# Point at which the constants, masks and dt weights are loaded during the memory key/value projection

A Trainium2 kernel in Tile, reviewed for correctness before it was run.

## The reference

~~~python
import math
import jax, jax.numpy as jnp
from jax import lax
import numpy as np
D_MODEL = 1024
BATCH = 1
SEQ = 1024
DEPTH = 1
DEC_BATCH = 8
DEC_SEQ = 4
PAST_LEN = 8192
PAGE_SIZE = 128
D_MIX = 2 * D_MODEL
POOL_WIDTH = D_MIX // 4
POOL_WINDOWS = (2, 4, 8, 16)
POOL_GROUPS = len(POOL_WINDOWS)
POOL_GDIM = POOL_WIDTH // POOL_GROUPS
POOL_BUF = max(POOL_WINDOWS) - 1
SSD_WIDTH = D_MIX // 2
SSD_HEAD_DIM = 64
SSD_HEADS = SSD_WIDTH // SSD_HEAD_DIM
SSD_GROUPS = 2
SSD_HPG = SSD_HEADS // SSD_GROUPS
SSD_STATE = 128
SSD_CHUNK = 128
SSD_GN = SSD_GROUPS * SSD_STATE
SSD_CONV_DIM = SSD_WIDTH + 2 * SSD_GN
CONV_WIDTH = 4
LRU_WIDTH = D_MIX // 4
LRU_HEADS = 8
LRU_HDIM = LRU_WIDTH // LRU_HEADS
LRU_C = 8.0
N_MEM = 256
MEM_HEADS = 4
MEM_HDIM = D_MODEL // MEM_HEADS
D_FF = -(-8 * D_MODEL // (3 * 256)) * 256
EPS = 1e-6
OFF_POOL = 0
OFF_Z = OFF_POOL + POOL_WIDTH
OFF_XBC = OFF_Z + SSD_WIDTH
OFF_DT = OFF_XBC + SSD_CONV_DIM
OFF_GATE = OFF_DT + SSD_HEADS
OFF_LRU = OFF_GATE + LRU_WIDTH
N_IN = OFF_LRU + LRU_WIDTH
kernel_name = "hybrid_pool_ssd_rglru_memxattn_step"
F32 = jnp.float32
def rmsnorm(x, g):
    xf = x.astype(F32)
    var = jnp.mean(xf * xf, axis=-1, keepdims=True)
    return (xf * lax.rsqrt(var + EPS) * g.astype(F32)).astype(x.dtype)
def causal_dwconv(x, buf, w, b):
    L = x.shape[1]
    xp = jnp.concatenate([buf.astype(x.dtype), x], axis=1)
    y = b
    for k in range(CONV_WIDTH):
        y = y + w[k] * xp[:, k:k + L]
    return y, xp[:, -(CONV_WIDTH - 1):]
def pool_mixer(u, buf, pos0, w_grp, scale):
    B, L, _ = u.shape
    up = jnp.concatenate([buf.astype(u.dtype), u], axis=1).astype(F32)
    cs = jnp.pad(jnp.cumsum(up, axis=1), ((0, 0), (1, 0), (0, 0)))
    end = cs[:, POOL_BUF + 1:]
    pos = pos0 + jnp.arange(L)
    outs = []
    for g, w in enumerate(POOL_WINDOWS):
        sl = slice(g * POOL_GDIM, (g + 1) * POOL_GDIM)
        start = cs[:, POOL_BUF + 1 - w:POOL_BUF + 1 - w + L, sl]
        cnt = jnp.minimum(pos + 1, w).astype(F32)[None, :, None]
        outs.append((end[..., sl] - start) / cnt)
    pooled = jnp.concatenate(outs, axis=-1) - up[:, POOL_BUF:]
    pooled = pooled.reshape(B, L, POOL_GROUPS, POOL_GDIM)
    y = jnp.einsum('blgc,gcd->blgd', pooled, w_grp.astype(F32)).reshape(B, L, POOL_WIDTH)
    y = y * scale.astype(F32)
    return y.astype(u.dtype), up[:, -POOL_BUF:].astype(u.dtype)
def ssd_mixer(z, xbc, dt_raw, conv_buf, h0, conv_w, conv_b, dt_bias, a_log, d_skip, norm_g):
    B, L, _ = z.shape
    G, K, P, N = SSD_GROUPS, SSD_HPG, SSD_HEAD_DIM, SSD_STATE
    xbc, new_conv = causal_dwconv(xbc, conv_buf, conv_w, conv_b)
    xbc = jax.nn.silu(xbc).astype(F32)
    xs = xbc[..., :SSD_WIDTH].reshape(B, L, G, K, P)
    Bm = xbc[..., SSD_WIDTH:SSD_WIDTH + SSD_GN].reshape(B, L, G, N)
    Cm = xbc[..., SSD_WIDTH + SSD_GN:].reshape(B, L, G, N)
    dt = jax.nn.softplus(dt_raw.astype(F32) + dt_bias.astype(F32)).reshape(B, L, G, K)
    A = -jnp.exp(a_log.astype(F32)).reshape(G, K)
    Q = min(SSD_CHUNK, L)
    nC = -(-L // Q)
    pad = nC * Q - L
    def chunk(t):
        t = jnp.pad(t, ((0, 0), (0, pad)) + ((0, 0),) * (t.ndim - 2))
        return t.reshape((B, nC, Q) + t.shape[2:])
    xs, Bm, Cm, dt = chunk(xs), chunk(Bm), chunk(Cm), chunk(dt)
    acs = jnp.cumsum(dt * A, axis=2)
    xdt = xs * dt[..., None]
    acs_t = jnp.einsum('bcqgk->bcgkq', acs)
    seg = acs_t[..., :, None] - acs_t[..., None, :]
    mask = jnp.tril(jnp.ones((Q, Q), dtype=bool))
    Lmat = jnp.where(mask, jnp.exp(jnp.where(mask, seg, 0.0)), 0.0)
    CB = jnp.einsum('bclgn,bcsgn->bcgls', Cm, Bm)
    y_diag = jnp.einsum('bcgls,bcgkls,bcsgkp->bclgkp', CB, Lmat, xdt)
    decay_st = jnp.exp(acs[:, :, -1:] - acs)
    states = jnp.einsum('bcsgn,bcsgk,bcsgkp->bcgkpn', Bm, decay_st, xdt)
    chunk_decay = jnp.exp(acs[:, :, -1])
    def step(h, inp):
        st, dec = inp
        return h * dec[..., None, None] + st, h
    h_init = h0.astype(F32).reshape(B, G, K, P, N)
    hT, starts = lax.scan(step, h_init, (jnp.moveaxis(states, 1, 0), jnp.moveaxis(chunk_decay, 1, 0)))
    starts = jnp.moveaxis(starts, 0, 1)
    y_off = jnp.einsum('bclgn,bcgkpn,bclgk->bclgkp', Cm, starts, jnp.exp(acs))
    y = y_diag + y_off + xs * d_skip.astype(F32).reshape(G, K)[..., None]
    y = y.reshape(B, nC * Q, SSD_WIDTH)[:, :L]
    y = rmsnorm(y * jax.nn.silu(z.astype(F32)), norm_g)
    return y.astype(z.dtype), new_conv, hT.reshape(B, SSD_HEADS, P, N).astype(z.dtype)
def rglru_mixer(gate_in, xr, conv_buf, h0, pos0, conv_w, conv_b, wa, ba, wx, bx, lam):
    B, L, _ = xr.shape
    xc, new_conv = causal_dwconv(xr, conv_buf, conv_w, conv_b)
    xf = xc.astype(F32)
    xh = xf.reshape(B, L, LRU_HEADS, LRU_HDIM)
    r = jax.nn.sigmoid(jnp.einsum('blhi,hij->blhj', xh, wa.astype(F32)) + ba.astype(F32)).reshape(B, L, LRU_WIDTH)
    i = jax.nn.sigmoid(jnp.einsum('blhi,hij->blhj', xh, wx.astype(F32)) + bx.astype(F32)).reshape(B, L, LRU_WIDTH)
    log_a = -LRU_C * r * jax.nn.softplus(-lam.astype(F32))
    a = jnp.exp(log_a)
    pos = pos0 + jnp.arange(L)
    mult = jnp.where((pos == 0)[None, :, None], 1.0, jnp.sqrt(-jnp.expm1(2.0 * log_a)))
    b_in = mult * i * xf
    b_in = b_in.at[:, 0].add(a[:, 0] * h0.astype(F32))
    def comb(lhs, rhs):
        a1, b1 = lhs
        a2, b2 = rhs
        return a1 * a2, a2 * b1 + b2
    _, h = lax.associative_scan(comb, (a, b_in), axis=1)
    y = h * jax.nn.gelu(gate_in.astype(F32))
    return y.astype(xr.dtype), new_conv, h[:, -1].astype(xr.dtype)
def mem_attention(u, k, v, wq, wo):
    B, L, _ = u.shape
    q = (u @ wq).reshape(B, L, MEM_HEADS, MEM_HDIM)
    s = jnp.einsum('blhd,bmhd->bhlm', q, k).astype(F32) * (MEM_HDIM ** -0.5)
    p = jax.nn.softmax(s, axis=-1).astype(v.dtype)
    o = jnp.einsum('bhlm,bmhd->blhd', p, v).reshape(B, L, D_MODEL)
    return o @ wo
def run_trunk(x, pos0, pool_s, sconv_s, ssd_s, lconv_s, lru_s, mem_k, mem_v, W):
    h = x
    n_pool, n_sconv, n_ssd, n_lconv, n_lru = [], [], [], [], []
    for l in range(DEPTH):
        u = rmsnorm(h, W['norm_mix'][l])
        proj = jnp.einsum('bld,de->ble', u, W['w_in'][l])
        ya, s1 = pool_mixer(proj[..., OFF_POOL:OFF_Z], pool_s[l], pos0, W['pool_w'][l], W['pool_scale'][l])
        yb, s2, s3 = ssd_mixer(proj[..., OFF_Z:OFF_XBC], proj[..., OFF_XBC:OFF_DT], proj[..., OFF_DT:OFF_GATE],
                               sconv_s[l], ssd_s[l], W['ssd_conv_w'][l], W['ssd_conv_b'][l], W['ssd_dt_bias'][l],
                               W['ssd_a_log'][l], W['ssd_d'][l], W['ssd_norm'][l])
        yc, s4, s5 = rglru_mixer(proj[..., OFF_GATE:OFF_LRU], proj[..., OFF_LRU:N_IN], lconv_s[l], lru_s[l], pos0,
                                 W['lru_conv_w'][l], W['lru_conv_b'][l], W['lru_wa'][l], W['lru_ba'][l],
                                 W['lru_wx'][l], W['lru_bx'][l], W['lru_lambda'][l])
        h = h + jnp.concatenate([ya, yb, yc], axis=-1) @ W['w_out'][l]
        h = h + mem_attention(rmsnorm(h, W['norm_mem'][l]), mem_k[l], mem_v[l], W['w_mem_q'][l], W['w_mem_o'][l])
        u = rmsnorm(h, W['norm_ffn'][l])
        h = h + (jax.nn.silu(u @ W['w_ffn_gate'][l]) * (u @ W['w_ffn_up'][l])) @ W['w_ffn_down'][l]
        n_pool.append(s1); n_sconv.append(s2); n_ssd.append(s3); n_lconv.append(s4); n_lru.append(s5)
    y = rmsnorm(h, W['norm_final'])
    return (y, jnp.stack(n_pool), jnp.stack(n_sconv), jnp.stack(n_ssd), jnp.stack(n_lconv), jnp.stack(n_lru))
def setup_inputs(seed: int = 0) -> dict:
    key = jax.random.key(seed)
    ks = iter(jax.random.split(key, 64))
    def nrm(shape, scale=1.0):
        return jax.random.normal(next(ks), shape, F32) * scale
    def gain(shape):
        return 1.0 + nrm(shape, 0.02)
    dt0 = jnp.exp(jax.random.uniform(next(ks), (DEPTH, SSD_HEADS), F32, math.log(1e-3), math.log(1e-1)))
    base = jax.random.uniform(next(ks), (DEPTH, LRU_WIDTH), F32, 0.9, 0.999) ** (1.0 / LRU_C)
    return {
        "x_prompt": nrm((BATCH, SEQ, D_MODEL)),
        "x_sample": nrm((DEC_BATCH, DEC_SEQ, D_MODEL)),
        "mem_prompt": nrm((BATCH, N_MEM, D_MODEL)),
        "state_pool": nrm((DEPTH, DEC_BATCH, POOL_BUF, POOL_WIDTH)),
        "state_ssd_conv": nrm((DEPTH, DEC_BATCH, CONV_WIDTH - 1, SSD_CONV_DIM)),
        "state_ssd": nrm((DEPTH, DEC_BATCH, SSD_HEADS, SSD_HEAD_DIM, SSD_STATE), 0.1),
        "state_lru_conv": nrm((DEPTH, DEC_BATCH, CONV_WIDTH - 1, LRU_WIDTH)),
        "state_lru": nrm((DEPTH, DEC_BATCH, LRU_WIDTH)),
        "cache_mem_k": nrm((DEPTH, DEC_BATCH, N_MEM, MEM_HEADS, MEM_HDIM)),
        "cache_mem_v": nrm((DEPTH, DEC_BATCH, N_MEM, MEM_HEADS, MEM_HDIM)),
        "norm_mix": gain((DEPTH, D_MODEL)),
        "w_in": nrm((DEPTH, D_MODEL, N_IN), D_MODEL ** -0.5),
        "pool_w": nrm((DEPTH, POOL_GROUPS, POOL_GDIM, POOL_GDIM), POOL_GDIM ** -0.5),
        "pool_scale": gain((DEPTH, POOL_WIDTH)),
        "ssd_conv_w": nrm((DEPTH, CONV_WIDTH, SSD_CONV_DIM), CONV_WIDTH ** -0.5),
        "ssd_conv_b": nrm((DEPTH, SSD_CONV_DIM), 0.01),
        "ssd_dt_bias": dt0 + jnp.log(-jnp.expm1(-dt0)),
        "ssd_a_log": jnp.log(jax.random.uniform(next(ks), (DEPTH, SSD_HEADS), F32, 1.0, 16.0)),
        "ssd_d": gain((DEPTH, SSD_HEADS)),
        "ssd_norm": gain((DEPTH, SSD_WIDTH)),
        "lru_conv_w": nrm((DEPTH, CONV_WIDTH, LRU_WIDTH), CONV_WIDTH ** -0.5),
        "lru_conv_b": nrm((DEPTH, LRU_WIDTH), 0.01),
        "lru_wa": nrm((DEPTH, LRU_HEADS, LRU_HDIM, LRU_HDIM), LRU_HDIM ** -0.5),
        "lru_ba": nrm((DEPTH, LRU_HEADS, LRU_HDIM), 0.01),
        "lru_wx": nrm((DEPTH, LRU_HEADS, LRU_HDIM, LRU_HDIM), LRU_HDIM ** -0.5),
        "lru_bx": nrm((DEPTH, LRU_HEADS, LRU_HDIM), 0.01),
        "lru_lambda": jnp.log(base / (1.0 - base)),
        "w_out": nrm((DEPTH, D_MIX, D_MODEL), D_MIX ** -0.5),
        "norm_mem": gain((DEPTH, D_MODEL)),
        "w_mem_q": nrm((DEPTH, D_MODEL, D_MODEL), D_MODEL ** -0.5),
        "w_mem_k": nrm((DEPTH, D_MODEL, D_MODEL), D_MODEL ** -0.5),
        "w_mem_v": nrm((DEPTH, D_MODEL, D_MODEL), D_MODEL ** -0.5),
        "w_mem_o": nrm((DEPTH, D_MODEL, D_MODEL), D_MODEL ** -0.5),
        "norm_ffn": gain((DEPTH, D_MODEL)),
        "w_ffn_gate": nrm((DEPTH, D_MODEL, D_FF), D_MODEL ** -0.5),
        "w_ffn_up": nrm((DEPTH, D_MODEL, D_FF), D_MODEL ** -0.5),
        "w_ffn_down": nrm((DEPTH, D_FF, D_MODEL), D_FF ** -0.5),
        "norm_final": gain((D_MODEL,)),
    }
def reference(x_prompt, x_sample, mem_prompt, state_pool, state_ssd_conv, state_ssd, state_lru_conv, state_lru,
              cache_mem_k, cache_mem_v, norm_mix, w_in, pool_w, pool_scale, ssd_conv_w, ssd_conv_b, ssd_dt_bias,
              ssd_a_log, ssd_d, ssd_norm, lru_conv_w, lru_conv_b, lru_wa, lru_ba, lru_wx, lru_bx, lru_lambda,
              w_out, norm_mem, w_mem_q, w_mem_k, w_mem_v, w_mem_o, norm_ffn, w_ffn_gate, w_ffn_up, w_ffn_down,
              norm_final):
    W = dict(norm_mix=norm_mix, w_in=w_in, pool_w=pool_w, pool_scale=pool_scale, ssd_conv_w=ssd_conv_w,
             ssd_conv_b=ssd_conv_b, ssd_dt_bias=ssd_dt_bias, ssd_a_log=ssd_a_log, ssd_d=ssd_d, ssd_norm=ssd_norm,
             lru_conv_w=lru_conv_w, lru_conv_b=lru_conv_b, lru_wa=lru_wa, lru_ba=lru_ba, lru_wx=lru_wx,
             lru_bx=lru_bx, lru_lambda=lru_lambda, w_out=w_out, norm_mem=norm_mem, w_mem_q=w_mem_q,
             w_mem_o=w_mem_o, norm_ffn=norm_ffn, w_ffn_gate=w_ffn_gate, w_ffn_up=w_ffn_up,
             w_ffn_down=w_ffn_down, norm_final=norm_final)
    dt = x_prompt.dtype
    p_mem_k = jnp.einsum('bmd,lde->lbme', mem_prompt, w_mem_k).reshape(DEPTH, BATCH, N_MEM, MEM_HEADS, MEM_HDIM)
    p_mem_v = jnp.einsum('bmd,lde->lbme', mem_prompt, w_mem_v).reshape(DEPTH, BATCH, N_MEM, MEM_HEADS, MEM_HDIM)
    z_pool = jnp.zeros((DEPTH, BATCH, POOL_BUF, POOL_WIDTH), dt)
    z_sconv = jnp.zeros((DEPTH, BATCH, CONV_WIDTH - 1, SSD_CONV_DIM), dt)
    z_ssd = jnp.zeros((DEPTH, BATCH, SSD_HEADS, SSD_HEAD_DIM, SSD_STATE), dt)
    z_lconv = jnp.zeros((DEPTH, BATCH, CONV_WIDTH - 1, LRU_WIDTH), dt)
    z_lru = jnp.zeros((DEPTH, BATCH, LRU_WIDTH), dt)
    y_prompt, p_pool, p_sconv, p_ssd, p_lconv, p_lru = run_trunk(
        x_prompt, 0, z_pool, z_sconv, z_ssd, z_lconv, z_lru, p_mem_k, p_mem_v, W)
    y_sample, s_pool, s_sconv, s_ssd, s_lconv, s_lru = run_trunk(
        x_sample, PAST_LEN, state_pool, state_ssd_conv, state_ssd, state_lru_conv, state_lru,
        cache_mem_k, cache_mem_v, W)
    return (y_prompt, y_sample, p_pool, p_sconv, p_ssd, p_lconv, p_lru, p_mem_k, p_mem_v,
            s_pool, s_sconv, s_ssd, s_lconv, s_lru)
_first_inputs = setup_inputs
def setup_inputs(seed=0):
    import zlib
    import numpy as np
    out = dict(_first_inputs(seed))
    spreads = {}
    factors = {'pool_scale': 8.0,
     'ssd_conv_b': 3.544,
     'ssd_d': 7.522,
     'ssd_norm': 4.805,
     'lru_ba': 8.0,
     'lru_bx': 8.0,
     'norm_mem': 8.0,
     'norm_ffn': 4.798,
     'norm_final': 2.726}
    for name, (base, spread) in spreads.items():
        noise = np.random.default_rng([zlib.crc32(name.encode()), seed]).standard_normal(out[name].shape)
        drawn = base * np.exp(spread * noise) if base else spread * noise
        out[name] = __import__('jax').numpy.asarray(drawn.astype(out[name].dtype))
    for name, factor in factors.items():
        out[name] = (out[name] * factor).astype(out[name].dtype)
    return out
_narrow_inputs = setup_inputs
def setup_inputs(seed=0):
    out = dict(_narrow_inputs(seed))
    wider = {'pool_scale': 3.07, 'ssd_d': 3.74, 'norm_mem': 4.81, 'norm_final': 3.06}
    for name, times in wider.items():
        mean = out[name].mean()
        out[name] = (mean + times * (out[name] - mean)).astype(out[name].dtype)
    return out
_drawn_inputs = setup_inputs
def setup_inputs(seed=0):
    import zlib
    import numpy as np
    out = dict(_drawn_inputs(seed))
    spreads = {}
    factors = {}
    for name, (base, spread) in spreads.items():
        noise = np.random.default_rng([zlib.crc32(name.encode()), seed]).standard_normal(out[name].shape)
        drawn = base * np.exp(spread * noise) if base else spread * noise
        out[name] = __import__('jax').numpy.asarray(drawn.astype(out[name].dtype))
    for name, factor in factors.items():
        out[name] = (out[name] * factor).astype(out[name].dtype)
    return out
~~~

## The kernel before

This version read memory that it had not written, or went out of bounds:

~~~text
RuntimeError: Attempt to read data for sbuf tensor msk_72 (id: 7) accessed memory that's uninitialized
~~~

Parts that the change does not touch are left out, as marked.

~~~python
import heapq
import itertools
from contextlib import ExitStack
import concourse.bass as bass
import concourse.tile as tile
from concourse import mybir
from concourse._compat import with_exitstack
F32 = mybir.dt.float32
F32R = mybir.dt.float32r
AF = mybir.ActivationFunctionType
OP = mybir.AluOpType
PSUM = bass.MemoryType.PSUM
P = 128
SEQ, NB, NS = 1024, 8, 4
ST = NB * NS
T = SEQ + ST
CW = 352
NCH = 3
LASTP = SEQ - 2 * CW
DM = 1024
KD = DM // P
FF = 2816
FT = FF // P
NG, GK = 3, 3
F0 = NG * GK * 2
NB8 = ("B11", "B12", "B21", "B22", "T1", "T2", "T3", "T4")
LAST = ((0, 384), (384, 768), (768, T))
POOL_WINDOWS = (2, 4, 8, 16)
EPS = 1e-6
NCK = SEQ // P
CY = 15 + CW
TH = T // 2
HB = TH // 2
# ... lines 34 to 41 left out
COFF, NCONST = _offsets()
MOFF = dict(tri=(0, 128), ident=(128, 256), tris=(256, 352), blk=(352, 448), bsel=(448, 456))
NMASK = 456
# ... lines 45 to 48 left out
NSMALL = _at
@with_exitstack
def hybrid_step(ctx, tc, xT, memT, consts_d, masks_d, wbd_d, poolw_d, spool_d, w_kv, w_xbc, w_dt, w_lg, w_pool, w_z, h0_d,
# ... lines 52 to 55 left out
    cp = ctx.enter_context(tc.tile_pool(name="cp", bufs=1))
    wp = ctx.enter_context(tc.tile_pool(name="wp", bufs=2))
    sl = ctx.enter_context(tc.tile_pool(name="sl", bufs=28))
    ps_ = ExitStack()
    ps = ps_.enter_context(tc.tile_pool(name="ps", bufs=4, space=PSUM))
    dr = ctx.enter_context(tc.tile_pool(name="dr", bufs=1, space=bass.MemoryType.DRAM))
# ... lines 62 to 66 left out
    def slot(dt=F32, name="s"):
        return sl.tile([P, T], dt, tag="slot", name=nm(name))
# ... lines 69 to 83 left out
    def mmps():
        return ps.tile([P, CW], F32, tag="mm", name=nm("mm"), bufs=3)
    def smps(shape=(P, 512), name="sm"):
        return ps.tile(list(shape), F32, tag="sm", name=nm(name), bufs=sm_bufs)
    def load_split(src, n, second):
        hi = wp.tile([P, n], F32R, tag="whi", name=nm("whi"), bufs=2, padded_shape=[P, 1024])
        lo = wp.tile([P, n], F32R, tag="wlo", name=nm("wlo"), bufs=2, padded_shape=[P, 1024])
        split_into(src, n, hi, lo, second)
        return hi, lo
    def split_into(src, n, hi, lo, second=nc.vector):
        for a in range(0, n, 512):
            b = min(a + 512, n)
            raw = wp.tile([P, b - a], F32, tag="wraw", name=nm("wraw"), bufs=3, padded_shape=[P, 512])
# ... lines 97 to 121 left out
            xh, xl = xs[k]
            nc.tensor.matmul(out, whi[:, a:b], xh[:, cols], start=k == 0, stop=False)
            nc.tensor.matmul(out, whi[:, a:b], xl[:, cols], start=False, stop=False)
            nc.tensor.matmul(out, wlo[:, a:b], xh[:, cols], start=False, stop=k == kk - 1)
            if k == kk // 2 - 1:
                tick()
        tick()
    def ch(c):
        return slice(c * CW, (c + 1) * CW)
    cst = cp.tile([P, NCONST], F32, name="cst")
    msk = cp.tile([P, NMASK], F32, name="msk")
    ones = cp.tile([P, P], F32, name="ones")
    nc.vector.memset(ones, 1.0)
    def cc(name, i=None, n=1):
        a, b = COFF[name]
        return cst[:, a:b] if i is None else cst[:, a + i:a + i + n]
    def mk(name):
        a, b = MOFF[name]
        return msk[:, a:b]
    ident = mk("ident")
    tri = mk("tri")
    tris = mk("tris")[:ST]
    sp = ctx.enter_context(tc.tile_pool(name="sp", bufs=2))
    def newton(r, v, q):
        nc.scalar.activation(q, v, AF.Sqrt)
        nc.vector.reciprocal(r, q)
        nc.vector.tensor_tensor(q, r, r, op=OP.mult)
        nc.vector.tensor_tensor(q, q, v, op=OP.mult)
        nc.vector.tensor_scalar(q, q, -0.5, 1.5, op0=OP.mult, op1=OP.add)
        nc.vector.tensor_tensor(r, r, q, op=OP.mult)
    ready = [True] * NCH
    def rstd(c, acc, rbc, n0=0, n1=2):
        ready[c] = False
        yield n0
        pv = smps(name="pv")
        w = (P, P, CW - 2 * P)
        for t in range(3):
            nc.tensor.matmul(pv[:w[t], t:t + 1], acc[:, t * P:t * P + w[t]], ones[:, :1], start=True, stop=True)
        v = sp.tile([P, 3], F32, tag="nv", name=nm("nv"))
        r = sp.tile([P, 3], F32, tag="nr", name=nm("nr"))
        q = sp.tile([P, 3], F32, tag="nq", name=nm("nq"))
        nc.gpsimd.memset(v, 1.0)
        nc.vector.tensor_scalar(v[:, :2], pv[:, :2], 1.0 / DM, EPS, op0=OP.mult, op1=OP.add)
        nc.vector.tensor_scalar(v[:w[2], 2:], pv[:w[2], 2:3], 1.0 / DM, EPS, op0=OP.mult, op1=OP.add)
        newton(r, v, q)
        yield n1
        pb = smps(name="pb")
        for t in range(3):
            nc.tensor.transpose(pb[:, t * P:t * P + w[t]], r[:w[t], t:t + 1].to_broadcast([w[t], P]), ident[:w[t], :w[t]])
        nc.scalar.activation(rbc[:, ch(c)], pb[:, :CW], AF.Copy)
        ready[c] = True
    def scaled(c, fn):
        while not ready[c]:
            yield 1
        fn()
    def square_into(acc, src, first, tmp, eng=nc.gpsimd):
        if first:
            nc.scalar.activation(acc, src, AF.Square)
        else:
            nc.scalar.activation(tmp, src, AF.Square)
            eng.tensor_tensor(acc, acc, tmp, op=OP.add)
    def upair(hi, lo, src, gname, m, cols):
        nc.scalar.activation(hi[:, cols], src, AF.Copy, scale=cc(gname, m))
        nc.vector.scalar_tensor_tensor(lo[:, cols], src, cc(gname, m), hi[:, cols].bitcast(F32), op0=OP.mult, op1=OP.subtract)
    ya_dram = dr.tile([P, 8, T], F32, name="ya_dram")
    acs_dram = dr.tile([P, P], F32, name="acs_dram")
    h_dram = dr.tile([P, 8, T], F32, name="h_dram")
    hid_dram = dr.tile([P, FT // 2, 8, TH], F32, name="hid_dram")
    mx_ = ExitStack()
    tp = mx_.enter_context(tc.tile_pool(name="tp", bufs=2))
    sd = mx_.enter_context(tc.tile_pool(name="sd", bufs=1))
    outs = sd.tile([P, NSMALL], F32, name="outs")
    def so(name):
        a, b = SOFF[name]
        return outs[:, a:b]
    def token_rstd(acc, r, v, q):
        pv = smps(name="pv")
        for t in range(9):
            n = min(P, T - t * P)
            nc.tensor.matmul(pv[:n, t:t + 1], acc[:, t * P:t * P + n], ones[:, :1], start=True, stop=True)
        nc.gpsimd.memset(v, 1.0)
        nc.vector.tensor_scalar(v[:, :8], pv[:, :8], 1.0 / DM, EPS, op0=OP.mult, op1=OP.add)
        nc.vector.tensor_scalar(v[:ST, 8:], pv[:ST, 8:9], 1.0 / DM, EPS, op0=OP.mult, op1=OP.add)
        newton(r, v, q)
    kv_order = ExitStack()
    kv_order.enter_context(tc.manual_schedule(engines={mybir.EngineType.Activation, mybir.EngineType.DVE}))
    mhi = [slot(F32R, "mhi")[:, :DM].rearrange("p (k m) -> p k m", k=4) for _ in range(2)]
    mlo = [slot(F32R, "mlo")[:, :DM].rearrange("p (k m) -> p k m", k=4) for _ in range(2)]
    mr = [slot(name="mraw")[:, :DM].rearrange("p (k m) -> p k m", k=4) for _ in range(2)]
    raws = [slot(name="kvw")[:, :DM] for _ in range(6)]
    kvw = {}
    def issue(i, a=0, b=DM):
        nc.sync.dma_start(raws[i % 6][:, a:b], w_kv[i][:, a:b])
    def split(i, part=(0, DM)):
        if part[0] == 0:
            kvw[i] = slot(F32R, "kvh")[:, :DM], slot(F32R, "kvl")[:, :DM]
        b = slice(*part)
        hi, lo = (t[:, b] for t in kvw[i])
        nc.scalar.activation(hi, raws[i % 6][:, b], AF.Copy)
        nc.vector.tensor_tensor(lo, raws[i % 6][:, b], hi.bitcast(F32), op=OP.subtract)
    mem3 = memT.rearrange("(k p) m -> p k m", p=P)
    def load_mem(j, a, b):
        nc.sync.dma_start(mr[j][:, a:b], mem3[:, 4 * j + a:4 * j + b, :])
    def split_mem(j, a, b):
        for k in range(a, b, 2):
            e = min(k + 2, b)
            nc.scalar.activation(mhi[j][:, k:e], mr[j][:, k:e], AF.Copy)
            nc.vector.tensor_tensor(mlo[j][:, k:e], mr[j][:, k:e], mhi[j][:, k:e].bitcast(F32), op=OP.subtract)
    load_mem(0, 0, 1)
    issue(0, 0, P)
    load_mem(0, 1, 2)
    issue(0, P, 512)
    load_mem(0, 2, 4)
    issue(0, 512, DM)
    load_mem(1, 0, 4)
    split_mem(0, 0, 1)
    split(0, (0, P))
    split_mem(0, 1, 2)
    split(0, (P, 512))
    split_mem(0, 2, 4)
    split(0, (512, DM))
    split_mem(1, 0, 4)
    mpairs = [(mhi[k // 4][:, k % 4, :], mlo[k // 4][:, k % 4, :]) for k in range(KD)]
    for i in range(1, 5):
        issue(i)
    u = []
    rb0 = slot(name="rbc")
    acc = slot(name="acc")
    xs = []
    def rstd_all():
        yield 0
        t9 = tp.tile([P, 27], F32, tag="cy", name="t9", bufs=5, padded_shape=[P, CY])
        r, v, q = t9[:, :9], t9[:, 9:18], t9[:, 18:]
        token_rstd(acc, r, v, q)
        yield 1
        for a in range(0, 9, 4):
            pb = smps(name="pb")
            n = min(T - a * P, 512)
            for t in range(a, min(a + 4, 9)):
                w = min(P, T - t * P)
                nc.tensor.transpose(pb[:, (t - a) * P:(t - a) * P + w], r[:w, t:t + 1].to_broadcast([w, P]), ident[:w, :w])
            nc.scalar.activation(rb0[:, a * P:a * P + n], pb[:, :n], AF.Copy)
    def norm_x(c):
        if c == 0:
            u.extend((slot(F32R, "uh"), slot(F32R, "ul")) for _ in range(KD))
        for k in range(KD):
            x, (hi, lo) = xs[k][:, ch(c)], u[k]
            nc.vector.scalar_tensor_tensor(x, x, cc("gmix", k), rb0[:, ch(c)], op0=OP.mult, op1=OP.mult)
            nc.scalar.activation(hi[:, ch(c)], x, AF.Copy)
            (nc.gpsimd if k % 2 else nc.vector).tensor_tensor(lo[:, ch(c)], x, hi[:, ch(c)].bitcast(F32), op=OP.subtract)
    def beside(i):
        if 0 <= i - 1 < KD:
            x = slot(name="x")
            nc.sync.dma_start(x, xT[(i - 1) * P:(i - 1 + 1) * P, :])
            xs.append(x)
        if i + 5 < 16:
            issue(i + 5)
        if i + 1 < 16:
            split(i + 1)
        k = i - 1 - 1
        if 0 <= k < KD:
            square_into(acc, xs[k], k == 0, slot(name="sq") if k else None, nc.vector)
        if k == KD - 1:
            spawn(rstd_all())
    for m in range(8):
        beside(m)
        pk = ps.tile([P, 256], F32, tag="mm", name=nm("pk"), bufs=3)
        unit(pk, kvw[m], mpairs, slice(0, 256), KD)
        kt = tp.tile([P, 256], F32, tag="cy", name=nm("kt"), bufs=5, padded_shape=[P, CY])
        nc.scalar.activation(kt, pk, AF.Copy)
        nc.scalar.dma_start(ktT[m * P:(m + 1) * P, :], kt)
    wdt = tp.tile([P, KD * 16], F32, tag="cy", name="wdt", bufs=5, padded_shape=[P, CY])
    wdt3 = wdt.rearrange("p (k n) -> p k n", k=KD)
    dpad = slot(F32R, name="dpad")[:, :DM]
    dpad3 = dpad.rearrange("p (k n) -> p k n", k=KD)
    nc.gpsimd.memset(dpad.bitcast(F32), 0.0)
    pv = [ps.tile([P, 512], F32, tag="mm", name=nm("pvv"), bufs=3) for _ in range(3)] + [smps(name="pvv")]
    for k in range(KD):
        beside(8 + k)
        if k == 3:
            nc.sync.dma_start(cst, consts_d)
            nc.sync.dma_start(msk, masks_d)
            nc.sync.dma_start(wdt, w_dt)
        whi, wlo = kvw[8 + k]
        for i in range(2):
            for j in range(2):
                a, e = slice(i * P, (i + 1) * P), slice(j * 512, (j + 1) * 512)
                hi, lo = mpairs[k]
                nc.tensor.matmul(pv[2 * i + j], hi[:, a], whi[:, e], start=k == 0, stop=False)
                nc.tensor.matmul(pv[2 * i + j], lo[:, a], whi[:, e], start=False, stop=False)
                nc.tensor.matmul(pv[2 * i + j], hi[:, a], wlo[:, e], start=False, stop=k == KD - 1)
        tick()
    nc.scalar.activation(dpad3[:, :, :16], wdt3, AF.Copy)
    nc.vector.tensor_tensor(dpad3[:, :, 32:48], wdt3, dpad3[:, :, :16].bitcast(F32), op=OP.subtract)
    drain()
    kv_order.close()
    norm_x(0)
    for i in range(2):
        for j in range(2):
            vn = sd.tile([P, 512], F32, tag="seg", name=nm("vn"), bufs=4)
            if j:
                nc.scalar.activation(vn, pv[2 * i + j], AF.Copy)
            else:
                nc.vector.tensor_copy(vn, pv[2 * i + j])
            nc.scalar.dma_start(vN[i * P:(i + 1) * P, j * 512:j * 512 + 512], vn)
    for c in range(1, NCH):
        norm_x(c)
    def softplus(p, x, n):
        tt = lambda tag: tp.tile([P, n], F32, tag=tag, name=nm("sp"), bufs=1, padded_shape=[P, CY])
        e, t, s = tt("lr"), tt("li"), tt("lh")
        nc.vector.tensor_scalar(e, x, -1.0, None, op0=OP.mult)
        nc.vector.tensor_tensor(e, e, x, op=OP.min)
        nc.scalar.activation(e, e, AF.Exp)
        nc.vector.tensor_scalar(t, e, 2.0, None, op0=OP.add)
        nc.vector.reciprocal(t, t)
        nc.vector.tensor_tensor(t, t, e, op=OP.mult)
        nc.vector.tensor_tensor(s, t, t, op=OP.mult)
        nc.vector.tensor_scalar(p, s, 1.0 / 19, None, op0=OP.mult)
        for d in (17, 15, 13, 11, 9, 7, 5, 3):
            nc.vector.scalar_tensor_tensor(p, p, 1.0 / d, s, op0=OP.add, op1=OP.mult)
        nc.vector.scalar_tensor_tensor(p, p, 1.0, t, op0=OP.add, op1=OP.mult)
        nc.vector.tensor_scalar(t, x, 0.0, None, op0=OP.max)
        nc.vector.scalar_tensor_tensor(p, p, 2.0, t, op0=OP.mult, op1=OP.add)
    dtT = slot(name="dtT")
    dA = sd.tile([P, 144], F32, name="dA")
    acs = sd.tile([P, 144], F32, name="acs")
    dst = sd.tile([P, 144], F32, name="dst")
    eacs = sd.tile([P, 144], F32, name="eacs")
    cd = sd.tile([P, 256], F32, name="cd")
    dt = sd.tile([P, 144], F32, name="dt")
    m4 = sd.tile([P, 4], F32, name="m4")
    hb = sd.tile([P, 8], F32, name="hb")
    def dt_unit(c):
        p = mmps()
        for k in range(KD):
            for j in range(2):
                nc.tensor.matmul(p, dpad3[:, k, :], u[k][j][:, ch(c)], start=k + j == 0, stop=k + j == KD)
        nc.scalar.activation(dtT[:48, ch(c)], p[:48], AF.Copy)
        if c == NCH - 1:
            spawn(time_steps())
    def time_steps():
        dts = tp.tile([48, 96], F32, tag="cy", name="dts", bufs=5, padded_shape=[P, CY])
        nc.vector.tensor_copy(dts.rearrange("p (r t) -> p r t", r=3), dtT[:48, None, SEQ:].to_broadcast([48, 3, ST]))
        yield 3
        pt = smps(name="pdt")
        for t in range(9):
            n = P if t < 8 else 96
            nc.tensor.transpose(pt[:n, t * 48:(t + 1) * 48], dtT[:48, t * P:(t + 1) * P] if t < 8 else dts, ident[:48, :48])
        dtx = tp.tile([P, 144], F32, tag="cy", name="dtx", bufs=5, padded_shape=[P, CY])
        nc.gpsimd.memset(dtx, 0.0)
        dth = lambda n, a, t0, t1: pt[:n, t0 * 48:t1 * 48].rearrange("p (t h) -> p t h", h=48)[:, :, a:a + 16]
        for n, t0, t1 in ((P, 0, 8), (96, 8, 9)):
            d3 = dtx[:n, t0 * 16:t1 * 16].rearrange("p (t h) -> p t h", h=16)
            nc.vector.tensor_tensor(d3, dth(n, 0, t0, t1), cc("dtb")[:n, None, :].to_broadcast([n, t1 - t0, 16]), op=OP.add)
            nc.vector.tensor_tensor(d3, d3, dth(n, 32, t0, t1), op=OP.add)
        softplus(dt, dtx, 144)
        aneg = sd.tile([P, 16], F32, name="aneg")
        nc.scalar.activation(aneg, cc("alog"), AF.Exp)
        nc.vector.tensor_scalar(aneg, aneg, -1.0, None, op0=OP.mult)
        nc.vector.tensor_tensor(dA.rearrange("p (t h) -> p t h", h=16), dt.rearrange("p (t h) -> p t h", h=16),
                                aneg[:, None, :].to_broadcast([P, 9, 16]), op=OP.mult)
        dAb = tp.tile([ST, NB, 16], F32, tag="cy", name="dAb", bufs=5, padded_shape=[P, 23, 16])
        nc.vector.tensor_tensor(dAb, dA[:ST, None, 128:].to_broadcast([ST, NB, 16]),
                                mk("bsel")[:ST][:, :, None].to_broadcast([ST, NB, 16]), op=OP.mult)
        nc.vector.tensor_scalar(m4, cc("lam"), -1.0, None, op0=OP.mult)
        spl = sd.tile([P, 4], F32, name="spl")
        softplus(spl, m4, 4)
        nc.vector.tensor_scalar(m4, spl, -4.0, None, op0=OP.mult)
        nc.vector.tensor_scalar(hb[:, :4], cc("lba"), 0.5, None, op0=OP.mult)
        nc.vector.tensor_scalar(hb[:, 4:], cc("lbx"), 0.5, None, op0=OP.mult)
        yield 8
        pa = smps(name="pa")
        nc.tensor.matmul(pa[:, 0:128], tri, dA[:, :128], start=True, stop=True)
        nc.tensor.matmul(pa[:96, 128:144], tris, dA[:ST, 128:], start=True, stop=True)
        nc.tensor.matmul(pa[:, 144:272], ones, dA[:, :128], start=True, stop=True)
        nc.tensor.matmul(pa[:96, 272:288], mk("blk")[:ST], dA[:ST, 128:], start=True, stop=True)
        nc.tensor.matmul(pa[:, 288:416], ones[:ST], dAb.rearrange("p b h -> p (b h)"), start=True, stop=True)
        nc.gpsimd.memset(acs, 0.0)
        nc.vector.tensor_copy(acs[:, :128], pa[:, :128])
        nc.vector.tensor_copy(acs[:96, 128:], pa[:96, 128:144])
        nc.gpsimd.memset(dst, 0.0)
        nc.vector.tensor_tensor(dst[:, :128], pa[:, 144:272], acs[:, :128], op=OP.subtract)
        nc.vector.tensor_tensor(dst[:96, 128:], pa[:96, 272:288], acs[:96, 128:], op=OP.subtract)
        nc.scalar.activation(dst, dst, AF.Exp)
        nc.scalar.activation(eacs, acs, AF.Exp)
        nc.scalar.activation(cd[:, :128], pa[:, 144:272], AF.Exp)
        nc.scalar.activation(cd[:, 128:], pa[:, 288:416], AF.Exp)
        yield 4
        pat = smps((P, P), name="pat")
        nc.tensor.transpose(pat, acs[:, :128], ident)
        at = tp.tile([P, P], F32, tag="cy", name="acsT", bufs=5, padded_shape=[P, CY])
        nc.vector.tensor_copy(at, pat)
        nc.sync.dma_start(acs_dram, at)
    c0 = COFF["conv"][0]
    nc.vector.tensor_scalar(cst[:, c0:c0 + 60], cst[:, c0:c0 + 60], 0.5, None, op0=OP.mult)
    smp = lambda t: t.rearrange("p (b j) -> p b j", b=NB)
    def conv_unit(c, psum, conv_i, sstate, pout, sout, prev, y):
        raw = tp.tile([P, 3 + CW], F32, tag="raw", name=nm("raw"), bufs=3)
        if c == 0:
            nc.gpsimd.memset(raw[:, :3], 0.0)
        else:
            nc.gpsimd.tensor_copy(raw[:, :3], prev[:, CW:CW + 3])
        w = [cc("conv", conv_i * 5 + j) for j in range(5)]
        n = CW if c < 2 else LASTP
        nc.scalar.activation(raw[:, 3:], psum, AF.Copy)
        nc.scalar.activation(y, psum, AF.Identity, scale=w[3], bias=w[4])
        for j in (2, 1, 0):
            nc.vector.scalar_tensor_tensor(y[:, :n], raw[:, j:j + n], w[j], y[:, :n], op0=OP.mult, op1=OP.add)
        if c == 2:
            rs = tp.tile([P, NB, 7], F32, tag="rs", name=nm("rs"), bufs=2)
            nc.gpsimd.tensor_copy(rs[:, :, 0:3], smp(sstate))
            nc.gpsimd.tensor_copy(rs[:, :, 3:7], smp(raw[:, 3 + n:]))
            for j in (2, 1, 0):
                nc.vector.scalar_tensor_tensor(smp(y[:, n:]), rs[:, :, j:j + 4], w[j], smp(y[:, n:]), op0=OP.mult, op1=OP.add)
            nc.gpsimd.tensor_copy(pout, raw[:, n:n + 3])
            nc.gpsimd.tensor_copy(smp(sout), rs[:, :, 4:7])
        return raw
    xbc = [None] * 12
    def xbc_proj(tiles):
        for m in tiles:
            w = next(weights)
            xbc[m] = slot(name=f"xbc{m}_")
            raw = None
            for c in range(NCH):
                if m == 8:
                    dt_unit(c)
                p = mmps()
                unit(p, w, u, ch(c), KD)
                y = tp.tile([P, CW], F32, tag="cy", name=nm("cy"), bufs=5, padded_shape=[P, CY])
                raw = conv_unit(c, p, m, cc("sconv", m * 24, 24), so("psconv")[:, m * 3:m * 3 + 3],
                                so("ssconv")[:, m * 24:m * 24 + 24], raw, y)
                o = xbc[m][:, ch(c)]
                nc.scalar.activation(o, y, AF.Tanh)
                nc.vector.scalar_tensor_tensor(o, o, 1.0, y, op0=OP.add, op1=OP.mult)
    r8 = lambda t: t.rearrange("p (h q) -> p h q", h=8)
    def ssd_prompt(g):
        Bt, Ct = xbc[8 + g], xbc[10 + g]
        hs = sd.tile([P, 512], F32, tag=f"h{g}", name=nm("h"), bufs=1)
        tk = lambda c: slice(c * P, (c + 1) * P)
        h0 = lambda c: c * 16 + g * 8
        bc8 = lambda t, c: t[:, h0(c):h0(c) + 8][:, :, None].to_broadcast([P, 8, 64])
        def load(c):
            segs = [sd.tile([P, 4, P], F32, tag="seg", name=nm("seg"), bufs=4) for _ in range(2)]
            for q in range(2):
                nc.sync.dma_start(segs[q], acs_dram[None, h0(c) + 4 * q:h0(c) + 4 * q + 4, :].to_broadcast([P, 4, P]))
            return segs
        def first(c, segs):
            ea = sd.tile([P, 4, P], F32, tag="ea", name=nm("ea"), bufs=1)
            for q in range(2):
                seg, h = segs[q], h0(c) + 4 * q
                for i in range(2 if c else 0):
                    half = slice(i * 64, i * 64 + 64)
                    nc.scalar.activation(ea[half, 2 * q:2 * q + 2], seg[half].rearrange("p (j i) l -> p i j l", i=2)[:, i], AF.Exp)
                for j in range(4):
                    nc.vector.tensor_scalar(seg[:, j], seg[:, j], acs[:, h + j:h + j + 1], 0.0, op0=OP.subtract, op1=OP.min)
                nc.scalar.activation(seg, seg, AF.Exp)
            pcb = smps(name="pcb")
            nc.tensor.matmul(pcb[:, :P], Bt[:, tk(c)], Ct[:, tk(c)], start=True, stop=True)
            nc.tensor.transpose(pcb[:, P:2 * P], Bt[:, tk(c)], ident)
            cbm = sd.tile([P, P], F32, tag="cbm", name=nm("cbm"), bufs=1)
            nc.vector.tensor_tensor(cbm, pcb[:, :P], tri, op=OP.mult)
            btok = sd.tile([P, P], F32, tag="btok", name=nm("btok"), bufs=1)
# ... lines 484 to 487 left out
            xdt = sd.tile([P, 512], F32, tag="xdt", name=nm("xdt"), bufs=2)
            nc.vector.tensor_tensor(r8(xdt), r8(px), bc8(dt, c), op=OP.mult)
            xdd = sd.tile([P, 512], F32, tag="xdd", name=nm("xdd"), bufs=1)
# ... lines 491 to 494 left out
        def second(c, segs, ea, xdt, xdd, btok):
            yt = sd.tile([P, 4, P], F32, tag="yt", name=nm("yt"), bufs=1)
# ... lines 497 to 528 left out
    def ssd_sample(g):
# ... lines 530 to 532 left out
        cs = sd.tile([P, ST], F32, tag="cs", name=nm("cs"), bufs=1)
        nc.scalar.activation(cs, Ct[:, tk], AF.Copy)
        rep3 = lambda t: t[:, None, tk].to_broadcast([P, 3, ST])
        ex = sd.tile([ST, 8, 64], F32, tag="hx", name=nm("ex"), bufs=1, padded_shape=[P, 8, 64])
        nc.vector.tensor_copy(ex, eacs[:ST, hsl][:, :, None].to_broadcast([ST, 8, 64]))
        r3 = [tp.tile([P, 96], F32, tag="r3", name=nm("r3"), bufs=5) for _ in range(5)]
# ... lines 539 to 546 left out
        ebc = sd.tile([P, 4, ST], F32, tag="ebc", name=nm("ebc"), bufs=1)
# ... lines 548 to 551 left out
        cbm = sd.tile([ST, ST], F32, tag="cbms", name=nm("cbms"), bufs=1)
        nc.vector.tensor_tensor(cbm, pcb[:ST, :ST], tris[:, :ST], op=OP.mult)
        b3 = sd.tile([96, P], F32R, tag="b3", name=nm("b3"), bufs=1)
# ... lines 555 to 560 left out
        xdt = sd.tile([96, 512], F32, tag=f"h{g}", name=nm("xdts"), bufs=1, padded_shape=[P, 512])
        nc.vector.tensor_tensor(r8(xdt), r8(px[:96]), bcs(dt), op=OP.mult)
        xdd = sd.tile([96, 512], F32, tag="hx", name=nm("xdds"), bufs=1, padded_shape=[P, 512])
        nc.vector.tensor_tensor(r8(xdd), r8(xdt), bcs(dst), op=OP.mult)
        x3 = sd.tile([96, 512], F32R, tag="x3", name=nm("x3"), bufs=1)
# ... lines 566 to 572 left out
        seg = sd.tile([ST, 8, ST], F32, tag="segs", name=nm("segs"), bufs=1)
# ... lines 574 to 579 left out
        ysm = sd.tile([P, 4, ST], F32, tag="ysm", name=nm("ysm"), bufs=1)
# ... lines 581 to 585 left out
        yof = sd.tile([P, 4, ST], F32, tag="yof", name=nm("yof"), bufs=1)
# ... lines 587 to 589 left out
        def load_state(b):
            h0s.append(sd.tile([P, 512], F32, tag=tags[b % len(tags)], name=nm("h0"), bufs=1))
# ... lines 592 to 594 left out
        for b in range(NB):
# ... lines 596 to 598 left out
            bm = sd.tile([96, P], F32R, tag="bm", name=nm("bm"), bufs=1)
# ... lines 600 to 622 left out
    def lru_unit(t, c, p, raw, wbd, a, s, xgs):
        xc = tp.tile([P, CW], F32, tag="cy", name=nm("xc"), bufs=5, padded_shape=[P, CY])
# ... lines 625 to 631 left out
        lt = lambda n: tp.tile([P, CW], F32, tag="l" + n, name=nm("l" + n), bufs=1, padded_shape=[P, CY])
# ... lines 633 to 640 left out
        xg = tp.tile([P, CW], F32, tag="px", name=nm("xg"), bufs=3, padded_shape=[P, CY])
# ... lines 642 to 652 left out
        tv = tp.tile([P, NB], F32, tag="tv", name=nm("tv"), bufs=2)
# ... lines 654 to 659 left out
    def gate_unit(t, c, p, s):
        gt = tp.tile([P, CW], F32, tag="cy", name=nm("gt"), bufs=5, padded_shape=[P, CY])
# ... lines 662 to 665 left out
    def lru():
        for t in range(4):
            wbd = sd.tile([P, 2, P], F32, tag="wbd", name=nm("wbd"), bufs=2)
# ... lines 669 to 681 left out
    H = 15
    def pool_unit(g, win, c, p, raws, pw):
        n = CW if c < 2 else LASTP
        raw = tp.tile([P, H + CW], F32, tag="px", name=nm("praw"), bufs=3)
# ... lines 686 to 691 left out
        if c == 2:
            rs = tp.tile([P, NB, H + NS], F32, tag="prs", name=nm("prs"), bufs=1)
# ... lines 694 to 697 left out
        pl = tp.tile([P, CW], F32, tag="cy", name=nm("pl"), bufs=5, padded_shape=[P, CY])
        s, L, d, i, lo = raw, H + n, 1, 0, 0
        while d < win:
            o = tp.tile([P, H + CW], F32, tag=("li", "lh")[i], name=nm("pws"), bufs=1)
# ... lines 702 to 705 left out
        if c == 0:
            e = tp.tile([P, 16], F32, tag="pe", name=nm("pe"), bufs=1)
            nc.vector.tensor_tensor(e, s[:, H:H + 16], cc("icnt", g * 16, 16), op=OP.mult)
            nc.vector.tensor_tensor(pl[:, :16], e, raw[:, H:H + 16], op=OP.subtract)
        if c == 2:
            s, d, i, lo = rs, 1, 0, 0
            while d < win:
                o = tp.tile([P, NB, H + NS], F32, tag=f"psb{i}", name=nm("psb"), bufs=1)
# ... lines 714 to 720 left out
        ya = tp.tile([P, CW], F32, tag="lr", name=nm("ya"), bufs=1, padded_shape=[P, CY])
        nc.scalar.activation(ya, pp, AF.Copy, scale=cc("pscale", g))
        nc.scalar.dma_start(ya_dram[:, g, ch(c)], ya)
    def pool():
        for g, win in enumerate(POOL_WINDOWS):
            pw = sd.tile([P, P], F32, tag="wbd", name=nm("pw"), bufs=2, padded_shape=[P, 2 * P])
# ... lines 727 to 735 left out
    def z_proj(ms):
        for m in ms:
            if m == 0:
                z_acc.extend(sd.tile([P, CW], F32, tag="seg", name=nm("zacc"), bufs=4, padded_shape=[P, 512]) for _ in range(NCH))
# ... lines 740 to 742 left out
            for c in range(NCH):
                p = mmps()
                unit(p, w, u, ch(c), KD)
                zt = tp.tile([P, CW], F32, tag="cy", name=nm("zt"), bufs=5, padded_shape=[P, CY])
# ... lines 747 to 749 left out
                sq = tp.tile([P, CW], F32, tag="cy", name=nm("sq"), bufs=5, padded_shape=[P, CY]) if m else None
# ... lines 751 to 768 left out
    rp = ctx.enter_context(tc.tile_pool(name="rp", bufs=1))
    rbc = rp.tile([P, T], F32, tag="rbc", name="rbc_ssd")
    bp_ = ExitStack()
    bp = bp_.enter_context(tc.tile_pool(name="bp", bufs=1))
    h = [bp.tile([P, T], F32, tag="h", name=nm("h"), bufs=8) for _ in range(8)]
# ... lines 774 to 777 left out
    def reload():
        for i in range(8):
            t = bp.tile([P, T], F32, tag="yr", name=nm("yr"), bufs=2)
# ... lines 781 to 787 left out
    for m in range(8):
# ... lines 789 to 791 left out
        for c in range(NCH):
            p = mmps()
            unit(p, w, z_pairs, ch(c), 8)
            def evac(m=m, c=c, p=p):
                t = bp.tile([P, CW], F32, tag="ev", name=nm("ev"), bufs=3)
# ... lines 797 to 808 left out
    acc = rp.tile([P, T], F32, tag="acc", name="acc_mem", bufs=1)
    for m in range(8):
        w = next(weights)
        for c in range(NCH):
            p = mmps()
            unit(p, w, ypairs, ch(c), 8)
            tmp = bp.tile([P, CW], F32, tag="ev", name=nm("ev"), bufs=3)
# ... lines 816 to 818 left out
    s2 = ctx.enter_context(tc.tile_pool(name="s2", bufs=1))
    slot2 = lambda dt, name: s2.tile([P, T], dt, tag="slot2", name=nm(name), bufs=5)
    with ExitStack() as at:
        ap = at.enter_context(tc.tile_pool(name="ap", bufs=1))
        o = [None] * 8
        qq = [None] * 8
        rt = ap.tile([P, 9], F32, name="rt")
        nrt = ap.tile([P, 9], F32, name="nrt")
        def score_scale():
            yield 4
            token_rstd(acc, rt, *(ap.tile([P, 9], F32, name=t) for t in ("tv", "tq")))
            nc.vector.tensor_scalar(rt, rt, 1.0 / 16, None, op0=OP.mult)
            nc.vector.tensor_scalar(nrt, rt, -1.0, None, op0=OP.mult)
        def softmax(src, rows, out, t):
            mx = sp.tile([P, 1], F32, tag="mx", name=nm("mx"), bufs=4)
            sm = sp.tile([P, 1], F32, tag="smx", name=nm("smx"), bufs=4)
# ... lines 835 to 850 left out
        def raw_tile(src):
            t = ap.tile([P, 2, 256], F32, tag="kvraw", name=nm("kvraw"), bufs=3)
            nc.sync.dma_start(t, src)
            return t
        def cache_pairs():
            ahead = []
            for hd in range(4):
                for src in (kc_d, vc_d):
                    for b in range(NB):
                        hi = ap.tile([P, 2, 256], F32R, tag="kvhi", name=nm("kvhi"), bufs=3)
                        lo = ap.tile([P, 2, 256], F32R, tag="kvlo", name=nm("kvlo"), bufs=3)
# ... lines 862 to 870 left out
        diag = rp.tile([P, T], F32R, tag="rbc", name="diag")
        nc.gpsimd.memset(diag.bitcast(F32), 0.0)
        twice = ap.tile([2 * ST, ST], F32, name="twice")
# ... lines 874 to 876 left out
        def cached(name, side):
# ... lines 878 to 890 left out
            out = ap.tile([2 * ST, 256], F32, tag="cout", name=nm("cout"), bufs=1)
            nc.scalar.activation(out, pr, AF.Copy)
            return out
        def sample_head(hd):
# ... lines 895 to 901 left out
            pr = ap.tile([P, 256], F32, tag="prob", name=nm("probs"), bufs=4)
# ... lines 903 to 918 left out
        def head(hd):
# ... lines 920 to 926 left out
            for lt in range(13):
                if lt < 8:
# ... lines 929 to 933 left out
                    prs[lt] = ap.tile([P, 256], F32, tag="prob", name=nm("prob"), bufs=4)
                    softmax(pss, P, prs[lt], lt)
                if 2 <= lt < 10:
                    i = lt - 2
                    if i % 2 == 0:
                        pts[i // 2] = ap.tile([P, 2, 2, 256], F32R, tag="pt", name=nm("pt"), bufs=2)
# ... lines 940 to 990 left out
        rbc = rp.tile([P, T], F32, tag="rbc", name="rbc_ffn")
    fp_ = ExitStack()
    fp = fp_.enter_context(tc.tile_pool(name="fp", bufs=1, reuse_waits="tile"))
    def both(t, c):
        return t.rearrange("p (s t) -> p s t", s=2)[:, :, c * HB:(c + 1) * HB]
    def rstd2(c):
# ... lines 997 to 1001 left out
        v, r, q = (sp.tile([P, 6], F32, tag=t, name=nm(t)) for t in ("nv", "nr", "nq"))
# ... lines 1003 to 1036 left out
    def sums(c, n1):
        T4[c] = four(slot2(F32, "t4"))
        for k in range(4):
            u4 = UN.pop((k, c))
            tt = fp.tile([P, 4, HB], F32, tag="as", name=nm("tt"), bufs=2)
# ... lines 1042 to 1058 left out
    def hold():
        m = len(held)
        if m % 2 == 0:
            hold.at = [(wp if m < 4 else fp).tile([P, DM], F32R, tag=t if m < 4 else "b" + t, name=nm(t), bufs=2) for t in ("whi", "wlo")]
# ... lines 1063 to 1065 left out
    def lefts(pairs):
        raws = []
        def load(i):
            r = [fp.tile([P, DM], F32, tag="ar", name=nm("ar"), bufs=4, padded_shape=[P, T]) for _ in range(2)]
# ... lines 1070 to 1075 left out
        for i, (_, _, z) in enumerate(pairs):
# ... lines 1077 to 1083 left out
            sa, sb = (fp.tile([P, DM], F32, tag="as", name=nm("as"), bufs=2, padded_shape=[P, T]) for _ in range(2))
# ... lines 1085 to 1093 left out
    def split_left(srcs, z):
        pool, b = (fp, "b") if next(tiles) % 2 else (wp, "")
        hi, lo = (pool.tile([P, DM], F32R, tag=b + t, name=nm(t), bufs=2) for t in ("whi", "wlo"))
# ... lines 1097 to 1114 left out
    PRODUCTS = ("B11", 0, True), ("T2", 1, True), ("B21", 0, False), ("T3", 1, False), ("T1", 2, True), ("T4", 3, True), ("B22", 2, False)
    NF2 = FT // 2
    GW = 2 * GK * P
# ... lines 1118 to 1121 left out
    for c in range(2):
        for m in range(8):
# ... lines 1124 to 1130 left out
            if m:
                sq = fp.tile([P, 2, HB], F32, tag="sq2", name=nm("sq"), bufs=2)
# ... lines 1133 to 1146 left out
    ps = ps_.enter_context(tc.tile_pool(name="ps2", bufs=2, space=PSUM, reuse_waits="tile"))
    DOWN = ("B11", 0, True), ("T2", 1, True), ("B21", 0, False), ("T3", 2, True), ("T1", 3, True), ("T4", 2, False), ("B22", 3, False)
# ... lines 1149 to 1159 left out
    def strassen(kk, after, by_part=False, k0=0, table=PRODUCTS):
        G = {}
        if by_part:
            ws = [block() for _ in range(7)]
            for c in range(2):
                for i in range(7):
                    g = PRODUCTS[i][1]
                    if g not in G:
                        G[g] = ps.tile([P, 2, 512], F32, tag="st", name=nm("st"), bufs=3)
                    product(i, ws[i], G, c, kk)
                    after(i, slice(c, c + 1), G)
                G = {}
            return
        for i in range(7):
            g = table[i][1]
            if g not in G:
                G[g] = ps.tile([P, 2, 512], F32, tag="st", name=nm("st"), bufs=3)
# ... lines 1177 to 1210 left out
    def last_strip():
# ... lines 1212 to 1214 left out
        raw = wp.tile([P, nf * P], F32, tag="wraw", name=nm("wraw"), bufs=3)
# ... lines 1216 to 1253 left out
    for c in range(2):
        for n in range(4):
            whi, wlo = w4[n]
            st = ps.tile([P, 2, 512], F32, tag="st", name=nm("st"), bufs=3)
# ... lines 1258 to 1334 left out
    W = []
# ... lines 1336 to 1367 left out
    ps = ps_.enter_context(tc.tile_pool(name="ps3", bufs=4, space=PSUM, reuse_waits="tile"))
    if True:
        def finish(a, b, sq, n0, n1):
# ... lines 1371 to 1373 left out
            v, r, q = (fp.tile([P, 4], F32, tag=t, name=nm(t), bufs=2) for t in ("fv", "fr", "fq"))
# ... lines 1375 to 1393 left out
        for a, b in LAST:
            for m in range(8):
                p = ps.tile([P, b - a], F32, tag="mm", name=nm("mm"), bufs=3)
# ... lines 1397 to 1399 left out
                sq = fp.tile([P, b - a], F32, tag="ar", name=nm("sq"), bufs=4, padded_shape=[P, T])
# ... lines 1401 to 1411 left out
_OUTS = dict(yT=(DM, T), ktT=(DM, 256), vN=(256, DM), smallo=(P, NSMALL), pssd=(P, DM), sssd=(NB, P, DM))
def _layout(i):
# ... lines 1414 to 1444 left out
    m[:ST, 256:352] = np.tile((ss <= ls) & (ss // NS == ls // NS), 3)
    m[:ST, 352:448] = np.tile(ss // NS == ls // NS, 3)
# ... lines 1447 to 1491 left out
def kernel(**inputs):
# ... lines 1493 to 1497 left out
    args = {k: nc.dram_tensor(k, a.shape, mybir.dt.from_np(a.dtype), kind="ExternalInput").ap() for k, a in arrays.items()}
    args |= {k: nc.dram_tensor(k, s, F32, kind="ExternalOutput").ap() for k, s in _OUTS.items()}
# ... lines 1500 to 1504 left out
~~~

## The change

While the prompt's key/value projection streams its weights, the kernel also loads the tokens, sums their squares and forms the reciprocal norms, so that the main input projection can start sooner. The norm's broadcast goes through TensorE transposes and needs the identity held in the mask tile. The change issues the loads of the constants, masks and dt weights in the first trip of the value loop rather than the fourth, ahead of the background norm work that uses the masks.

~~~diff
--- before.py
+++ after.py
@@ -297,9 +297,9 @@
     nc.gpsimd.memset(dpad.bitcast(F32), 0.0)
     pv = [ps.tile([P, 512], F32, tag="mm", name=nm("pvv"), bufs=3) for _ in range(3)] + [smps(name="pvv")]
     for k in range(KD):
         beside(8 + k)
-        if k == 3:
+        if k == 0:
             nc.sync.dma_start(cst, consts_d)
             nc.sync.dma_start(msk, masks_d)
             nc.sync.dma_start(wdt, w_dt)
         whi, wlo = kvw[8 + k]
~~~

## The check

The check is the build for the chip, then a run in the instruction-level simulator with its race detector on. The run must end, and the outputs must be finite and agree with the reference within bounds. The ways it can end:

A. it passes
B. a data race: two accesses to the same memory (SBUF, PSUM or DRAM) that nothing orders, a PSUM bank conflict among them
C. a semaphore race: a wait that different increments can meet, or an increment or clear that is not ordered with a wait and can change what the wait sees
D. deadlock or hang: instructions wait on each other for ever, whether the build finds the cycle, the simulator stops, or the run times out
E. NaN or inf turns up in an output or on the way
F. wrong values: finite, but they differ from the reference by more than the check allows
G. a read of memory that was never written or still holds another tile's data, or an access out of bounds
H. the build refuses the kernel: no space, an operand or instruction that the hardware rules do not allow, or a check of the builder such as low-precision accumulation
I. the chip stops the program with an error

## The review, before the run

**The earlier failure.** `ident = mk("ident")` is a slice of `msk`. Its first reader is `rstd_all`, in `nc.tensor.transpose(..., ident[:w, :w])`. `beside(i)` spawns that generator when `k = i - 2` equals 7, so at `i = 9`, which is trip k=1 of the value loop.

The generator yields 0, then 1, and `tick()` runs at the end of each trip. The `spawn`/`tick` bodies are not shown. On the natural reading, the sums are emitted by the end of k=1 and the transposes by the end of k=2. The old load stood at k=3, after the reader in program order, so no read-after-write edge could exist. That matches the reported `msk` error.

**After the change.** The load follows `beside(8)` in trip k=0, and the spawn happens in `beside(9)`. Whatever delay `spawn` applies, the write is traced first and Tile orders the transposes behind it. The key loop also ticks inside `unit`, but nothing is spawned there.

**Other readers of the moved loads.**
- `cst`: its first shown use is `cc("gmix", k)` in `norm_x(0)`, after the loop. The in-place halving of the conv weights comes later still. Safe.
- `wdt`: read only by the two `dpad3` instructions after the loop. Safe.

**Slots.** `cst` and `msk` sit in `cp` with one buffer each and never wait. `wdt` and `t9` share tag `cy`, `bufs=5`. The first-write order is now kt0..kt7, wdt, t9; before, t9 probably preceded wdt.
- As ninth tile, `wdt` can follow kt3 and `t9` can follow kt4.
- Both kts end with a `ktT` store on the scalar queue, which depends only on earlier weights and matmuls.
- `wdt` lives to the end of the loop and `t9` to the last transpose, so two of five slots are held while no new `cy` tile is needed. No cycle.

**SP queue.** The three loads now precede `issue(14)` and `issue(15)`. If the wdt load waits for a kt store, those two weight loads wait too. The store needs only weights issued earlier, so this costs time and does not hang.
- `issue(14)` overwrites `raws[2]`, whose `split(8)` was traced in `beside(7)`.
- `issue(15)` overwrites `raws[3]`, read by `split(9)` in `beside(8)`.

**Manual order on ACT and DVE.** The Sqrt in `newton` waits for v, then the PE sums, `acc`, and the x7 load. That load is traced in `beside(8)` before the moved loads. Nothing in the chain depends on later ACT or DVE work.

**PSUM.** Three `pvv` tiles fill the `mm` tag and one takes an `sm` bank. `rstd_all` uses only `smps`. Its column sums are single start/stop matmuls in a different bank from the open accumulations. The value of `sm_bufs` is hidden, but the earlier version built with the same demand.

**Uninitialised reads in the norm.** `v` is memset whole before the 32-row tail write, so `newton` covers all nine columns. For t=8 the width is 32, and the transposes cover 512 + 512 + 32 = 1056 columns of `rb0`. `acc` is fully written by the first Square.

**Numerics.** The change alters no operand or arithmetic.

**Least trusted place.** The early stop hid everything after `rstd_all`: `norm_x` writing 16 `u` slots beside eight x slots, and the dt path. At that point x 8 + u 16 + rb0 + dpad is 26 of 28 slots. The slot plan had already passed the build, and the shown indices and shapes hold. What remains is a latent fault in parts the simulator never reached.

Chances: A 85%, B 2%, C 1%, D 3%, E 1%, F 3%, G 4%, H 1%, I 0%.

Forecast: A

## The result

The version passed the check. It also gave the right result on a Trainium2 chip.

## Why

**The load now precedes its first reader.** Only the trip number of three loads changed. The first shown reader of `msk` is `rstd_all`, through `ident[:w, :w]` in its transposes. `beside(i)` spawns it when `k = i - 1 - 1` equals 7, so `i = 9`. The value loop calls `beside(8 + k)`, so that is trip k=1.

With `if k == 0:` the line `nc.sync.dma_start(msk, masks_d)` is traced in trip 0, before the generator exists. Tile therefore sees write, then read, and makes the transposes wait for the load.

**The earlier run decides the cause.** With `if k == 3:` the simulator stopped on an uninitialised read of `msk_72`. The other shown readers of the masks (`tri`, `tris`, `blk`, `bsel`, the later uses of `ident`) stand after the loop. So the transposes must have been traced before the load of trip 3. A write traced after a read cannot supply it. The two versions differ only in this line, and the second passes.

Trips 1 and 2 were not run. Whether they are early enough depends on `spawn` and `tick`, which are not shown; trip 0 needs no such knowledge.

**The shared tag.** `wdt` and `t9` share `cy` with the eight `kt` tiles, five slots in all. Now `wdt` is the ninth tile and can take kt3's slot after its store. `t9` is the tenth and can follow kt4. Each store hangs on a copy and matmuls that stand earlier in code. Had `wdt` needed the slot of a tile whose release waits on `issue(14)` or `issue(15)`, which follow it on the same queue, a cycle could have closed.

**The manual order.** `manual_schedule` covers ACT and DVE. The Sqrt in `newton` waits for the column sums, which wait for `acc`, which waits for the last x tile. That tile's load is traced in `beside(8)`, ahead of the moved loads on the sync queue.

**The norm itself.** `token_rstd` writes only 32 rows of the last column, as `nc.vector.tensor_scalar(v[:ST, 8:], ...)`. The `nc.gpsimd.memset(v, 1.0)` over all of `v` fills the rest, so `newton` reads no unwritten rows. Without the memset, 96 rows of that column would be unwritten. The transposes and the copies after them then fill 512 + 512 + 32 = 1056 columns of `rb0`, exactly T.

**The other two moved loads.** The shown uses of `cst` begin at `norm_x(0)`, and `wdt` is read by the two `dpad3` instructions; both stand after the loop. No value changes.

**What is not settled.** The passing run covers the left-out lines, but does not show why each is safe. The real slot times and the value of `sm_bufs` cannot be read from the shown code. Nothing shows whether the new order costs or gains time.

## On a chip

The Trainium skill, "ScalarE: Activation LUTs", gives Sqrt a loose generation budget, and the code follows Sqrt with one refinement step in `newton`. For this version the stated run on a Trainium2 chip gave the right result; it does not show the margin.

## The review in hindsight

The review was right. The deciding step was the count that puts the spawn in trip k=1, joined with "Whatever delay `spawn` applies, the write is traced first and Tile orders the transposes behind it". That conclusion needs nothing from the hidden scheduler of background work.

One hedge was weaker than the evidence allowed. The review wrote that before the change "t9 probably preceded wdt". The earlier error already shows that the transposes were traced before the load of trip 3. Inside `rstd_all`, `t9` is made and written ahead of them, and the `wdt` load stood beside the `msk` load. So the old order was certain, and the swap in the `cy` tag was a real consequence of the change.

The place it trusted least, the code after the early stop, was a fair choice: the failed run could say nothing about it, and the passing run closed it.

## What to carry to other kernels

When a read of unwritten memory is reported on a tile that does get loaded, compare where the load and the first reader stand in traced order; work emitted by a background generator can come before a load written further down the loop. Count the trip in which the generator is spawned and put the load before it, so that the result does not hang on the generator's delays. When a load moves, recheck the slot order of every tag it shares and what now queues behind it on its issuing engine.
